# A change to a kernel

A Trainium2 kernel in raw Bass. Each change is traced through the code before it is run; then its result is given, and at the end why.

## The inputs

From the reference program:

~~~python
D_MODEL = 1024
BATCH = 1
SEQ = 512
DEPTH = 1
DEC_BATCH = 8
DEC_SEQ = 4
PAST_LEN = 2048
PAGE_SIZE = 128
HEAD_DIM = 64
N_MLSTM_HEADS = 8
N_NSA_HEADS = 8
N_KV_HEADS = 2
GQ = N_NSA_HEADS // N_KV_HEADS
MLSTM_W = N_MLSTM_HEADS * HEAD_DIM
NSA_W = N_NSA_HEADS * HEAD_DIM
MIX_WIDTH = MLSTM_W + NSA_W
KV_W = N_KV_HEADS * HEAD_DIM
MLSTM_CHUNK = 64
MLSTM_CONV = 4
CMP_BLOCK = 32
SEL_BLOCK = 64
SEL_TOPK = 16
WINDOW = 512
NSA_QBLOCK = 64
N_BUCKETS = 32
MAX_DISTANCE = 128
D_FF = 2688
FFN_CONV = 3
ALPHA = (2.0 * DEPTH) ** 0.25
BETA = (8.0 * DEPTH) ** -0.25
LN_EPS = 1e-5
IN_SIZES = (2 * MLSTM_W, MLSTM_W, MLSTM_W, N_MLSTM_HEADS, N_MLSTM_HEADS,
            NSA_W, KV_W, KV_W, KV_W, KV_W, KV_W, KV_W, 3 * N_NSA_HEADS)
IN_WIDTH = sum(IN_SIZES)
kernel_name = "hymba_mlstm_nsa_convffn_decode_step"
~~~

The reference program's inputs, by name, type and shape:

~~~text
x_prompt: float32 [1, 512, 1024]
x_sample: float32 [8, 4, 1024]
cache_nsa_kv: float32 [160, 128, 4, 2, 64]
cache_win_kv: float32 [8, 512, 2, 2, 64]
state_mlstm_c: float32 [8, 8, 64, 64]
state_mlstm_n: float32 [8, 8, 64]
state_mlstm_m: float32 [8, 8]
state_mlstm_conv: float32 [8, 3, 1024]
state_ffn_conv: float32 [8, 2, 5376]
page_table: int32 [8, 16]
w_in: float32 [1024, 3368]
b_in: float32 [3368]
mlstm_conv_w: float32 [4, 1024]
mlstm_conv_b: float32 [1024]
mlstm_norm_w: float32 [512]
nsa_pool_w: float32 [2, 32, 2]
rel_bias: float32 [32, 8]
w_out: float32 [1024, 1024]
ln1_w: float32 [1024]
ln1_b: float32 [1024]
w_up: float32 [1024, 5376]
b_up: float32 [5376]
ffn_conv_w: float32 [3, 5376]
ffn_conv_b: float32 [5376]
w_down: float32 [2688, 1024]
b_down: float32 [1024]
ln2_w: float32 [1024]
ln2_b: float32 [1024]
~~~

## The kernel

This version passes the check below. Parts that the changes do not touch are left out, as marked.

~~~python
import math
from contextlib import ExitStack
import numpy as np
import concourse.bass as bass
from concourse import mybir
F32 = mybir.dt.float32
F32R = mybir.dt.float32r
I32 = mybir.dt.int32
ALU = mybir.AluOpType
ACT = mybir.ActivationFunctionType
AX = mybir.AxisListType.X
D = 1024
KD = D // 128
T = 512
QT = T // 128
NB, TS = 8, 4
SG, GROUPS = 4, 2
ROWS = 32
NS = NB * TS
NT = T + NS
HALF = T // 2
H, HD = 8, 64
NG, GQ = 2, 4
ZT = 27
UP = 42
FT = UP // 2
# ... lines 27 to 31 left out
QUADS = PAGES // 4
SETS = 1 + QUADS
V_RING = 4
# ... lines 35 to 41 stand in the diff
WIN = 512
ALPHA = 2.0 ** 0.25
# ... lines 44 to 48 left out
Z_G, Z_NQ = 0, 1
Z_SK, Z_WK, Z_SV, Z_WV, Z_CK, Z_CV = 5, 6, 7, 8, 9, 10
Z_MQ, Z_MK, Z_MO, Z_MV = 11, 15, 19, 23
G_I, G_F, G_N = 0, 32, 64
def table(*widths):
    at, n = {}, 0
    for name, w in widths:
        at[name] = (n, w)
        n += w
# ... lines 58 to 64 stand in the diff
                  ("rowsel", 256))
NREL = 640
# ... lines 67 to 161 left out
def layer(nc, a):
    with ExitStack() as ctx:
        def sb(name, shape, dt=F32):
            return ctx.enter_context(nc.sbuf_tensor(name, shape, dt))
        def sem(name):
# ... lines 167 to 173 stand in the diff
                ("mixt", [128, KD, NT]),
                ("arena", [128, 11296]))]
        with ExitStack() as scope:
# ... lines 177 to 182 stand in the diff
        smem = sb("smem", [128, 2 * SCW])
        gfx = sb("gfx", [64, NT])
        gf = gfx[0:8, :]
        dsc = sb("dsc", [128, 1256])
# ... lines 187 to 195 left out
        s4 = sb("s4", [128, 32])
        var = sb("var", [128, 32])
        epsc = sb("epsc", [128, 1])
        sm = sb("sm", [128, 72])
        wpad = sb("wpad", [128, NG * (4 + 80 + 2 * CW)])
# ... lines 201 to 206 stand in the diff
            n, w = C128[name]
            return cst[:, n:n + w]
# ... lines 209 to 211 left out
        def vec(name, i, p0=0, p1=128):
            n = COL[name][0] + i
            return col[p0:p1, n:n + 1]
# ... lines 215 to 217 left out
        ident, causal, avg, ones = k128("ident"), k128("causal"), k128("avg"), k128("ones")
# ... lines 219 to 225 left out
        hm = dsc[:, 0:192].rearrange("p (n c) -> p n c", n=8)
        mc = dsc[:, 192:408].rearrange("p (n c) -> p n c", n=8)
# ... lines 228 to 234 stand in the diff
        rows = mixt[0:40, 0:4, :].rearrange("p k c -> p (k c)")[:, 0:2048].rearrange("p (s c) -> p s c", s=2)
        hc = zt[:, Z_MV:Z_MV + 4, :].rearrange("p k c -> p (k c)")[:, 0:2048].rearrange("p (j h d) -> p j h d", j=4, h=H)
# ... lines 237 to 239 left out
        def by_block(ap):
            return ap.rearrange("p (n c) -> p n c", c=128)
# ... lines 242 to 263 left out
        kcp = work[:, 3840:3856]
        mxs = work[:, 3856:3872].rearrange("p (n g) -> p n g", g=NG)
        den = work[:, 3872:3896]
        cmx = work[:, 3896:3904]
# ... lines 268 to 282 stand in the diff
        pages = arena[:, 8224:11296].rearrange("p (s c) -> p s c", s=PAGE_RING)
        vkey = arena[:, 8224:11296].rearrange("p (k s c) -> p k s c", k=6, s=SG)
        score = smem[:, :].rearrange("p (g c) -> p g c", g=GROUPS)
        pts = [k128("onehot")[:, 0:512], k128("maskw")]
# ... lines 287 to 299 left out
        st = sm[:, 40:56]
        gr = sm[:, 56:64]
        def wide(t, n=KD):
# ... lines 303 to 320 stand in the diff
        conv_done, silu_done = sem("conv_done"), sem("silu_done")
        dve_step, act_step, pool_step, pe_step = (sem(n) for n in ("dve_step", "act_step", "pool_step", "pe_step"))
        prep = sem("prep")
        stored = sem("stored")
        rel_sb, rel_out, tb_in = sem("rel_sb"), sem("rel_out"), sem("tb_in")
# ... lines 326 to 339 left out
        np_pv = sem("np_pv")
# ... lines 341 to 360 stand in the diff
        pg_used, nd_z, nd_qb, nd_pp, nd_pe = (sem(n) for n in ("pg_used", "nd_z", "nd_qb", "nd_pp", "nd_pe"))
# ... lines 362 to 375 left out
        def by_sequence(buf, n, width):
            at = buf.shape[2] - NB * width
            return buf[:, n % buf.shape[1], at:at + NB * width].rearrange("p (b t) -> p b t", b=NB)
        def bc(ap, n):
            return ap.unsqueeze(len(ap.shape)).broadcast_to(list(ap.shape) + [n])
# ... lines 381 to 383 left out
        I_OUT, I_UP, I_DOWN = ZT, ZT + KD, ZT + KD + UP
        def high(eng, out, src):
            return eng.activation(out, src, ACT.Copy)
        def low(eng, out, src, hi):
            return eng.tensor_tensor(out, src, hi.bitcast(F32), ALU.subtract)
# ... lines 389 to 452 left out
        def stream(eng, kind, part, issued, g, i, h):
            if h == 0 and g < GROUPS:
                done = ring_item(g, i, 1 if i < 0 else 3) + 1
# ... lines 456 to 475 left out
        def _(sp):
            def load_weights(i):
# ... lines 478 to 480 left out
                sp.dma_start(wring[:, i % RING, 0:width], w[n]).then_inc(w_land[i % RING], 16)
            for k in range(KD // 2):
                sp.dma_start(xt[:, 2 * k:2 * k + 2, :], a["xt"][:, 2 * k:2 * k + 2, :]).then_inc(xin[k], 16)
# ... lines 484 to 491 left out
            sp.wait_ge(consts, NCONST)
            for n in range(ZT):
# ... lines 494 to 497 left out
                if n == Z_CV + 2:
                    sp.wait_ge(z_dve, Z_CV)
                    sp.dma_start(a["out_zkv"], zt[:, Z_SK:Z_SK + 6, :]).then_inc(stored, 16)
                if n == Z_MO + 1:
                    sp.wait_ge(conv_done, 8)
# ... lines 503 to 508 stand in the diff
            sp.dma_start(ctv, a["ct"]).then_inc(sd_in, 16)
            sp.dma_start(ntv, a["nt"]).then_inc(sd_in, 16)
            sp.wait_ge(w_used, ZT)
            sp.dma_start(n0, a["n0"]).then_inc(sd_in, 16)
            for i in range(I_OUT, I_OUT + RING):
                load_weights(i)
            sp.wait_ge(ml_ce, QT)
            sp.dma_start(a["out_c_p"], carried[:, QT % 2]).then_inc(st_cp, 16)
            sp.wait_ge(sd_dve, 4)
            sp.dma_start(a["out_m_s"], s32[:, 24:32]).then_inc(stored, 16)
            sp.wait_ge(sd_cn, 4)
            sp.dma_start(a["out_c_s"], ctv).then_inc(st_cs, 16)
            sp.wait_ge(sd_end, 1)
            sp.dma_start(a["out_n_s"], n0).then_inc(st_n, 16)
            sp.wait_ge(sd_end, 2)
            sp.wait_ge(st_cs, 16)
            sp.wait_ge(stored, 64)
            sp.dma_start(a["out_win_s"], a["win"][:, TS:, :]).then_inc(stored, 16)
            sp.dma_start(hf, a["hf"]).then_inc(hist, 16)
            sp.wait_ge(np_mx, QT)
            for k in range(KD):
# ... lines 530 to 539 stand in the diff
                sp.wait_ge(s, 16)
        @block.gpsimd
        def _(pool):
# ... lines 543 to 590 left out
            for t in range(4):
                c3 = ctv[:, t, :].rearrange("p (b e) -> p b e", b=NB)
                pool.tensor_tensor(c3, c3, bc(scb[:, 8 * t:8 * t + 8], HD), ALU.mult).then_inc(sd_cm, 1)
            pool.wait_ge(st_cp, 16)
            pool.memset(scp, 0.0).then_inc(np_z, 1)
# ... lines 596 to 617 stand in the diff
                step(act, "act", ins)
            def constant(dst, name):
                act.dma_start(dst if name in ("ohp", "hm", "m0") else dst[tuple(slice(None) for _ in dst.shape)],
# ... lines 621 to 626 left out
            for k in range(KD):
                act.wait_ge(xin[k // 2], 16)
                high(act, arena_hi[:, k, :], xt[:, k, :]).then_inc(x_hi, 1)
# ... lines 630 to 633 left out
            def silu(n):
# ... lines 635 to 637 left out
                act.activation(zt[:, Z_MQ + n, T:NT].rearrange("p (b t) -> p b t", b=NB),
                               by_sequence(tq, n, 7)[:, :, 0:TS], ACT.Silu).then_inc(silu_done, 1)
            def conv_rows(m):
# ... lines 641 to 646 left out
                us = u[:, 515:571].rearrange("p (b t) -> p b t", b=NB)
# ... lines 648 to 652 left out
            def sigmoid_rows(n):
                if n == Z_G:
                    dst, src, b = gsig[:, :], q4[n % 2][G_N:G_N + 24], vec("b_in", n, G_N, G_N + 24)
                else:
                    dst, src, b = zt[:, n, :], q4[n % 2], vec("b_in", n)
# ... lines 658 to 683 left out
            def cmp_keys_t(p):
                t = bundle("cmp_keys", p)
                for g in range(NG):
                    q = slice(64 * g, 64 * g + 64)
                    for s in range(SG):
                        last = act.activation(kct[q, s].rearrange("p (u k c) -> p u k c", u=QUADS, k=4),
# ... lines 690 to 746 left out
            for n in range(ZT):
# ... lines 748 to 762 left out
                if n == Z_G:
                    act.wait_ge(g_pre, 1)
                    link(act.activation(lnb[:, :], gf, ACT.Abs))
                    link(act.activation(lnb[:, :], lnb[:, :], ACT.Exp, scale=-1.0))
# ... lines 767 to 774 stand in the diff
                for _, half in steps[2:]:
                    decode_half(*half)
            for i in range(QT + 1):
                n = 128 if i < QT else NS
                act.wait_ge(tok_t, 3 * i + 2)
                act.activation(tk[0:n, i, :], bank[5][0:n, :], ACT.Copy, scale=QS).then_inc(tok_k_ev, 1)
                act.wait_ge(tok_t, 3 * i + 3)
                act.activation(tkv[0:n, i, :, :].rearrange("p k c -> p (k c)"), bank[7][0:n, :],
                               ACT.Copy).then_inc(tok_k_ev, 1)
# ... lines 784 to 787 left out
            act.activation(var[:, :], var[:, :], ACT.Sqrt, bias=epsc[:, :], scale=1.0 / HD).then_inc(ml_sd, 1)
# ... lines 789 to 793 left out
            act.activation(at_sb, bank[4][0:32, 0:256], ACT.Copy).then_inc(sd_at, 1)
# ... lines 795 to 814 left out
            def probs_t(m):
# ... lines 816 to 818 left out
                for g in range(NG):
                    act.wait_ge(np_t, NG * m + g + 1)
                    act.activation(ptb[:, m % 2, g, 0:w], bank[4 + g][:, 0:w], ACT.Copy).then_inc(np_te, 1)
# ... lines 822 to 839 left out
            act.wait_ge(np_mx, QT)
# ... lines 841 to 847 stand in the diff
                act.wait_ge(ln_d, shifted_rows(base // KD, m))
                if m >= 2:
                    act.wait_ge(ln_a, (KD - 1) * (base // KD) + m - 1)
# ... lines 851 to 888 stand in the diff
                act.wait_ge(f_conv, 2 * i + 1)
                t = tf[:, 2 * i % 4, 0:560]
                act.activation(t, t, ACT.Gelu_apprx_tanh).then_inc(f_gelu, 1)
            def gated_hi(i):
                act.wait_ge(f_done, i + 1)
# ... lines 894 to 919 stand in the diff
                        gated_hi(n // 2 - 1)
            gated_hi(FT - 1)
            for m in range(KD):
                if m == 1:
                    shifted(1)
                    squared(KD, 0)
                for c in range(DOWN_PARTS):
                    i = I_DOWN + DOWN_PARTS * m + c
                    if i + 2 < len(ITEMS):
# ... lines 929 to 940 stand in the diff
                step(dve, "dve", ins)
            split_lo(dve, 0)
            for k in range(KD):
                dve.wait_ge(x_hi, k + 1)
                low(dve, xt_lo[:, k, :], xt[:, k, :], arena_hi[:, k, :]).then_inc(x_lo, 1)
# ... lines 946 to 969 left out
            def gates_in():
                dve.wait_ge(w_used, Z_G + 1)
                dve.wait_ge(gl_set, 2)
                for dst, p in ((gi, G_I), (gf, G_F)):
                    src, b = q4[Z_G % 2][p:p + 8], vec("b_in", Z_G, p, p + 8)
                    dve.tensor_scalar(dst[:, 0:T].rearrange("p (c t) -> p c t", c=2), src[:, :, 0:HALF], b, None, ALU.add)
                    last = dve.tensor_scalar(dst[:, T:NT], src[:, 1, HALF:HALF + NS], b, None, ALU.add)
# ... lines 977 to 1016 left out
            def sample_queries():
                dve.wait_ge(nd_z, 1)
                dve.wait_ge(z_dve, 4)
                for g in range(NG):
                    p = slice(64 * g, 64 * g + 64)
                    last = dve.tensor_copy(qb[p, :, 16 * g:16 * g + 16].rearrange("p b (j q) -> p b j q", j=GQ),
# ... lines 1023 to 1102 left out
            def to_mix(p):
                dve.wait_ge(nd_o, 2 * p + 2)
                for h in range(NG):
                    q = slice(64 * h, 64 * h + 64)
                    last = dve.tensor_copy(mixd[q, p].rearrange("p j (s q) -> p s j q", s=SG),
# ... lines 1108 to 1330 left out
            for t in range(4):
                last = dve.scalar_tensor_tensor(out=mixt[:, t, T:NT], in0=bank[4][:, 32 * t:32 * t + 32],
# ... lines 1333 to 1404 left out
            for k in range(KD):
                dve.wait_ge(m_hi, k + 1)
                low(dve, mixt_lo[:, k, :], mixt[:, k, :], arena_hi[:, k, :]).then_inc(m_lo, 1)
            def residual(base, m):
                t = xt[:, m, :]
                if base == 0:
                    if m == 0:
                        dve.wait_ge(xin2, 16 * KD)
# ... lines 1413 to 1420 stand in the diff
                dve.wait_ge(w_used, I_OUT + m + 1 if base == 0 else I_DOWN + DOWN_PARTS * (m + 1))
                t = xt[:, m, :]
                t2, p = t[:, 0:T].rearrange("p (c t) -> p c t", c=2), q4[m % 2]
                if base == 0 and m == 0:
                    dve.scalar_tensor_tensor(out=t2, in0=t2, scalar=ALPHA, in1=p[:, :, 0:HALF], op0=ALU.mult, op1=ALU.add)
                    dve.scalar_tensor_tensor(out=t[:, T:NT], in0=t[:, T:NT], scalar=ALPHA, in1=p[:, 1, HALF:HALF + NS],
                                             op0=ALU.mult, op1=ALU.add).then_inc(ln_d, 1)
                else:
# ... lines 1429 to 1470 stand in the diff
                residual(0, m)
                added(0, m)
# ... lines 1473 to 1480 stand in the diff
            def gate(i):
                dve.wait_ge(f_gelu, i + 1)
                dve.wait_ge(f_conv, 2 * i + 2)
                t1, t2 = tf[:, 2 * i % 4, :], tf[:, (2 * i + 1) % 4, :]
                s1, s2 = (by_sequence(tf, n, 6)[:, :, 0:TS] for n in (2 * i, 2 * i + 1))
                dve.tensor_tensor(zt[:, i, 0:T], t1[:, 0:T], t2[:, 0:T], ALU.mult)
# ... lines 1487 to 1526 stand in the diff
                    gate(n // 2 - 1)
                    if n >= 4:
                        gated_lo(n // 2 - 2)
# ... lines 1530 to 1538 stand in the diff
                    if i + 2 < len(ITEMS):
                        split_lo(dve, i + 2)
                added(KD, m)
# ... lines 1542 to 1556 stand in the diff
                for c in range(parts):
                    i = first + c
                    pe.wait_ge(w_lo, i + 1)
                    for k in range(kt):
                        kk = c * kt + k
                        if split is not None:
                            pe.wait_ge(split, kk + 1)
                        wh = whi[:, i % 2, 128 * k:128 * k + 128]
                        wl = wring_r[:, i % RING, 128 * k:128 * k + 128]
                        end = kk == parts * kt - 1
                        for n, (w, x) in enumerate(((wh, hi(kk)), (wh, lo(kk)), (wl, hi(kk)))):
                            pe.matmul(out[:, 0, 0:HALF], w, x[:, 0:HALF], start=(kk == 0 and n == 0),
                                      stop=(end and n == 2))
                            mm = pe.matmul(out[:, 1, 0:width - HALF], w, x[:, HALF:width],
                                           start=(kk == 0 and n == 0), stop=(end and n == 2))
                        if k == kt - 1:
                            mm.then_inc(w_used, 1)
                        for at, what, args in between:
                            if at == kk:
                                what(*args)
            def by_k(t):
                return lambda k: t[:, k, :]
# ... lines 1579 to 1592 left out
            def copied(*name):
# ... lines 1594 to 1957 left out
            def output(i, h, v, probs, start=False, stop=False):
                p, j = slice(64 * (h // 4), 64 * (h // 4) + 64), h % 4
                return pe.matmul(bank[6][p, 128 * j:128 * j + 128], v, probs, start=start, stop=stop,
                                 skip_group_check=True)
# ... lines 1962 to 2012 left out
                        cmp_transposed(i + 1)
# ... lines 2014 to 2026 stand in the diff
                if m >= 3:
                    pe.wait_ge(ln_d, shifted_rows(0, m - 2))
                project(q4[m % 2], I_OUT + m, 1, by_k(arena_hi), by_k(mixt_lo), KD, m_lo if m == 0 else None,
                        [(3, first_mean, (0,))] if m == 1 else ())
            def down_tile(m):
                if m == 2:
                    pe.wait_ge(ln_d, unshifted(1))
                elif m >= 3:
                    pe.wait_ge(ln_d, shifted_rows(1, m - 2))
                else:
                    pe.wait_ge(f_u, UP - 1 + m)
# ... lines 2038 to 2042 left out
            for n in range(UP):
# ... lines 2044 to 2064 stand in the diff
    qk, v, o, i, f, nq = start[0:6]
    gates = [-1] * 128
# ... lines 2067 to 2138 left out
def kernel(**inputs):
# ... lines 2140 to 2158 left out
    fc = o["fconv"].transpose(1, 0, 2).reshape(-1, 18)[inv]
# ... lines 2160 to 2167 left out
~~~

## The check

Each version is built for the chip and then run in the instruction-level simulator with its race detector on. The run must end, and the outputs must be finite and agree with the reference within bounds. A version can fail by a data race, a semaphore race, a deadlock, NaN or inf, wrong values, a read of memory that it has not written, or a refusal by the build. The simulator fills memory that was never written with NaN and refuses most reads of bytes that still belong to an earlier tile.

## Change 1, to the kernel above

~~~diff
--- before.py
+++ after.py
@@ -35,7 +35,6 @@
 FIRST, TAIL = 5, 21
 CW = 44
 PAIRS, LAG = QT * 2 * GQ, 2
-RAW, POOLED = 5, 6
 SCW = PAST + NB * TS
 POOL_PAGES = 160
 NBLK, TOPK = 32, 16
@@ -58,7 +57,6 @@
     return at, n
 COL, NCOL = table(("b_in", ZT), ("mconv_w", 32), ("mconv_b", 8), ("norm_w", 4), ("ln1_w", 8), ("ln1_b", 8),
                   ("b_up", UP), ("fconv_w", 3 * UP), ("fconv_b", UP), ("b_down", 8), ("ln2_w", 8), ("ln2_b", 8))
-LAST_ORDER = (0, 6, 1, 2, 7, 3, 4, 5)
 C128, NC128 = table(("ident", 128), ("causal", 128), ("avg", 128), ("ones", 128), ("hblk", 8), ("onehot", 580),
                       ("maskw", 512), ("maskn", 64), ("jsum", 128), ("headmask", 8), ("kvmask", 2))
 C32, NC32 = table(("trib", 32), ("selend", 32), ("selb", 8), ("bm", 8), ("maskb", 32),
@@ -167,7 +165,7 @@
             return ctx.enter_context(nc.semaphore(name))
         def large(suffix, dt):
             return [(name + suffix, shape, dt) for name, shape in (
-                ("xt", [128, KD, NT]),
+                ("xt", [128, KD, NT + 2]),
                 ("zt", [128, ZT, NT]),
                 ("wring", [128, RING, 1024]),
                 ("whi", [128, 2, 1024]),
@@ -177,6 +175,8 @@
             xt_r, zt_r, wring_r, whi, mixt_r, arena_r = (
                 scope.enter_context(nc.sbuf_tensor(*t)) for t in large("_r", F32R))
         xt, zt, wring, whi_f, mixt, arena = (sb(*t) for t in large("", F32))
+        raw_lo, work = xt_r, xt[:, :, :].rearrange("p k c -> p (k c)")
+        xt_r, xt = (t[:, :, 0:NT] for t in (xt_r, xt))
         cst = sb("cst", [128, NC128])
         c32 = sb("c32", [32, NC32])
         col = sb("col", [128, NCOL])
@@ -201,6 +201,7 @@
         relp = sb("relp", [128, 136])
         ptab = sb("ptab", [1, 128], I32)
         relrow = nc.dram_tensor("relrow", (H, 128, NREL), F32, kind="Internal")
+        relone = nc.dram_tensor("relone", (H, NREL), F32, kind="Internal")
         q4 = [ctx.enter_context(nc.psum_tensor(f"q{i}", [128, 2, 512], F32)) for i in range(4)]
         bank = [q4[i // 2][:, i % 2, :] for i in range(8)]
         def k128(name):
@@ -228,7 +229,6 @@
         ohp = smem[0:32, 2700:2700 + 2 * NREL]
         ctv = smem[:, 0:2048].rearrange("p (c n) -> p c n", c=4)
         vexp = smem[0:32, 2048:4096].rearrange("p (s c) -> p s c", s=4)
-        work = xt[:, :, :].rearrange("p k c -> p (k c)")
         comb = work[:, 0:520].rearrange("p (q t e) -> p q t e", q=2, t=4)
         sq = work[:, 520:1032].rearrange("p (h d) -> p h d", h=H)
         carried = work[:, 1040:1560].rearrange("p (s t e) -> p s t e", s=2, t=4)
@@ -268,15 +268,16 @@
         gsc = work[:, 3904:3912]
         dens = den[:, 8:].rearrange("p (n g) -> p n g", g=NG)
         shift, total, squares, sq_m = (smem[:, NT * n:NT * n + NT] for n in range(4))
-        mean, rstd = arena[:, 6000:6000 + NT], arena[:, 6600:6600 + NT]
-        scaled = [arena[:, 7200 + 600 * n:7200 + 600 * n + NT] for n in range(2)]
+        mean, rstd = dsc[:, 0:NT], dsc[:, NT:2 * NT]
+        spare = cst[:, C128["onehot"][0]:]
+        scaled = [spare[:, 600 * n:600 * n + NT] for n in range(2)]
         tf = smem[:, 0:2248].rearrange("p (s c) -> p s c", s=4)
         hf = smem[:, 2248:2248 + 672].rearrange("p (n c) -> p n c", n=UP)
         fc = smem[:, 2920:2920 + 756].rearrange("p (n c) -> p n c", n=UP)
         uf = zt[:, 21:27, :].rearrange("p k c -> p (k c)")[:, 0:2248].rearrange("p (s c) -> p s c", s=4)
         s32 = whi_f[0:32, 1, 864:1024]
         sc8 = sb("sc8", [8, 8])
-        rowsum = sb("rowsum", [128, 2, 2])
+        rowsum, tok5 = sm[:, 40:42], sm[:, 44:49]
         sw, biasw, ptw = arena[:, 4352:4896], arena[:, 4896:5408], arena[:, 5408:5920]
         qb = arena[:, 5920:6176].rearrange("p (b m) -> p b m", b=NB)
         vring = arena[:, 6176:8224].rearrange("p (k s c) -> p k s c", k=V_RING, s=SG)
@@ -303,18 +304,18 @@
             return t[:, 0:n * NT].rearrange("p (k c) -> p k c", k=n)
         xt_lo, mixt_lo, zt_lo = xt_r, mixt_r, zt_r
         arena_hi = wide(arena_r)
-        x1_hi = mixt_lo
-        f_hi_arena = wide(arena_r, FT - 1)
+        raw_hi = arena_r[:, 12 * NT:12 * NT + KD * (NT + 2)].rearrange("p (k c) -> p k c", k=KD)
+        f_hi_arena = wide(arena_r, 12)
         f_hi_last = zt_r[:, 21:27, :].rearrange("p k c -> p (k c)")[:, 2256:2256 + NT]
-        raw_hi, raw_lo = (zt_r[:, :, :].rearrange("p k c -> p (k c)")[:, n:n + KD * (NT + 2)]
-                          .rearrange("p (k c) -> p k c", k=KD) for n in (3 * NT, 3 * NT + KD * (NT + 2)))
         def f_hi_of(i):
-            return f_hi_arena[:, i, :] if i < FT - 1 else f_hi_last
+            if i < KD:
+                return mixt_r[:, i, :]
+            return f_hi_arena[:, i - KD, :] if i < FT - 1 else f_hi_last
         consts = sem("consts")
         xin = [sem(f"x_part{k}") for k in range(KD // 2)]
         w_hi, w_lo = sem("w_hi"), sem("w_lo")
         x_hi, x_lo, m_hi, m_lo = sem("x_hi"), sem("x_lo"), sem("m_hi"), sem("m_lo")
-        y_hi, y_lo, f_hi, f_lo = sem("y_hi"), sem("y_lo"), sem("f_hi"), sem("f_lo")
+        f_hi, f_lo = sem("f_hi"), sem("f_lo")
         w_land = [sem(f"w_land{i}") for i in range(RING)]
         w_used = sem("w_used")
         z_act, z_dve = sem("z_act"), sem("z_dve")
@@ -341,20 +342,21 @@
         st_cp, st_n, st_cs = sem("st_cp"), sem("st_n"), sem("st_cs")
         np_mx = sem("np_mx")
         xin2, hist = sem("xin2"), sem("hist")
-        ln_d, ln_q, ln_a, ln_y, ln_nd, ln_np = (sem(n) for n in ("ln_d", "ln_q", "ln_a", "ln_y", "ln_nd", "ln_np"))
+        ln_d, ln_q, ln_a, ln_y, ln_u = (sem(n) for n in ("ln_d", "ln_q", "ln_a", "ln_y", "ln_u"))
         ln_pe, ln_act, ln_dve = sem("ln_pe"), sem("ln_act"), sem("ln_dve")
         rw_hi, rw_lo, rw_u = sem("rw_hi"), sem("rw_lo"), sem("rw_u")
+        f_u, f_one, f_conv, f_gelu, f_done, f_last = (sem(n) for n in (
+            "f_u", "f_one", "f_conv", "f_gelu", "f_done", "f_last"))
         def unshifted(n):
             return (KD + 1) * n + 1
         def shifted_rows(n, m):
             return (KD + 1) * n + m + 2
-        MEANS = {"first": 1, "all": 2, "squares": 3}
-        STEPS = {"shift": 1, "mean2": 2, "mean": 3, "root": 4}
-        def summed(n, what):
-            return 3 * n + MEANS[what]
-        def stat(n, what):
-            return 4 * n + STEPS[what]
-        f_u, f_conv, f_gelu, f_done = (sem(n) for n in ("f_u", "f_conv", "f_gelu", "f_done"))
+        PE_STAT = {"first": 1, "mean": 2, "tokens": 3, "spread": 4}
+        ACT_STAT = {"shift": 1, "root": 2, "copied": 3}
+        def pe_stat(n, what):
+            return 4 * n + PE_STAT[what]
+        def act_stat(n, what):
+            return 3 * n + ACT_STAT[what]
         pg_land = [sem(f"pg_land{i}") for i in range(PAGE_RING)]
         v_land = [sem(f"v_land{i}") for i in range(V_RING)]
         wv_land = sem("wv_land")
@@ -503,6 +505,8 @@
                     sp.dma_start(a["out_mconv"], mc).then_inc(stored, 16)
                     sp.dma_start(a["out_m_p"], lnb[:, T - 1:T]).then_inc(stored, 16)
             sp.wait_ge(rel_out, 16)
+            sp.dma_start(relrow.ap(), relone.ap().unsqueeze(1).broadcast_to([H, 128, NREL])).then_inc(rel_out, 16)
+            sp.wait_ge(rel_out, 32)
             sp.wait_ge(nd_mx, GROUPS)
             shifted = bass.AP(tensor=relrow, offset=127, ap=[[NREL - 1, 128], [128 * NREL, H], [1, 512]])
             sp.dma_start(tb, shifted).then_inc(tb_in, 16)
@@ -530,10 +534,10 @@
                 sp.dma_start(xt[:, k, :], a["xt"][:, k, :]).then_inc(xin2, 16)
             for i in range(I_OUT + RING, len(ITEMS)):
                 load_weights(i)
-            sp.wait_ge(f_conv, UP)
+            sp.wait_ge(f_last, UP)
             sp.dma_start(a["out_fconv"], fc).then_inc(stored, 16)
-            for n, m in enumerate(LAST_ORDER):
-                sp.wait_ge(ln_y, KD + n + 1)
+            for m in range(KD):
+                sp.wait_ge(ln_y, m + 1)
                 sp.dma_start(a["out_y"][:, m, :], xt[:, m, :]).then_inc(stored, 16)
             sp.wait_ge(stored, 16 * (6 + KD))
             for s in (st_cp, st_n, st_cs):
@@ -596,22 +600,11 @@
             pool.wait_ge(np_mx, QT)
             pool.wait_ge(hist, 16)
             pool.memset(uf[:, :, 0:2], 0.0).then_inc(prep, 1)
-            def centred(m):
-                pool.tensor_tensor(xt[:, m, :], xt[:, m, :], mean, ALU.subtract).then_inc(ln_np, 1)
-            def unit(at, m):
-                pool.wait_ge(ln_np, at)
-                pool.tensor_tensor(xt[:, m, :], xt[:, m, :], rstd, ALU.mult).then_inc(ln_np, 1)
-            pool.wait_ge(ln_act, stat(0, "mean"))
-            pool.wait_ge(ln_dve, 2)
-            for m in range(POOLED):
-                centred(m)
-                unit(2 * m + 1, m)
-            pool.wait_ge(ln_act, stat(1, "mean"))
-            for m in range(POOLED, KD):
-                centred(m)
-            pool.wait_ge(ln_dve, 4)
-            for m in range(POOLED, KD):
-                unit(POOLED + m + 1, m)
+            for n in range(UP):
+                pool.wait_ge(f_u, n + 1)
+                pool.tensor_copy(fc[:, n, 0:2], uf[:, n % 4, 512:514])
+                pool.tensor_copy(fc[:, n, 2:18].rearrange("p (b t) -> p b t", b=NB),
+                                 by_sequence(uf, n, 6)[:, :, 4:6]).then_inc(f_last, 1)
         @block.scalar
         def _(act):
             def link(ins):
@@ -767,8 +760,7 @@
                     act.activation(lnb[:, :], lnb[:, :], ACT.Ln, bias=1.0).then_inc(g_ln, 1)
                 if n == 4:
                     act.wait_ge(rel_sb, 1)
-                    act.dma_start(relrow.ap(), ohp[0:8, NREL:2 * NREL].unsqueeze(1).broadcast_to([8, 128, NREL])) \
-                        .then_inc(rel_out, 16)
+                    act.dma_start(relone.ap(), ohp[0:8, NREL:2 * NREL]).then_inc(rel_out, 16)
                     act.wait_ge(g_col, 1)
                     act.activation(emp[:, 0:32], gcol[:, 32:64], ACT.Exp, scale=-1.0)
                     act.activation(emp[:, 64:160], emp[:, 64:160], ACT.Exp).then_inc(g_em, 1)
@@ -841,7 +833,7 @@
             for k in range(KD):
                 high(act, arena_hi[:, k, :], mixt[:, k, :]).then_inc(m_hi, 1)
             def shifted(n):
-                act.wait_ge(ln_pe, summed(n, "first"))
+                act.wait_ge(ln_pe, pe_stat(n, "first"))
                 act.activation(shift[:, 0:T].rearrange("p (c t) -> p c t", c=2), q4[2][:, :, 0:HALF], ACT.Copy, scale=float(KD))
                 act.activation(shift[:, T:NT], q4[2][:, 1, HALF:HALF + NS], ACT.Copy, scale=float(KD)).then_inc(ln_act, 1)
             def squared(base, m):
@@ -851,38 +843,20 @@
                 act.activation(squares if m == 0 else sq_m, xt[:, m, :], ACT.Square).then_inc(ln_q, 1)
             def raw_high(m):
                 act.activation(raw_hi[:, m, 0:NT], xt[:, m, :], ACT.Identity, scale=vec("ln1_w", m)).then_inc(rw_hi, 1)
-            def statistics(n):
-                act.wait_ge(ln_pe, summed(n, "all"))
-                act.activation(shift[:, 0:T].rearrange("p (c t) -> p c t", c=2), q4[2][:, :, 0:HALF], ACT.Square)
-                act.activation(shift[:, T:NT], q4[2][:, 1, HALF:HALF + NS], ACT.Square).then_inc(ln_act, 1)
-                act.activation(mean[:, 0:T].rearrange("p (c t) -> p c t", c=2), q4[2][:, :, 0:HALF], ACT.Copy)
-                act.activation(mean[:, T:NT], q4[2][:, 1, HALF:HALF + NS], ACT.Copy).then_inc(ln_act, 1)
+            def root(n):
                 act.wait_ge(ln_dve, 2 * n + 1)
-                act.activation(rstd, rstd, ACT.Sqrt, bias=epsc[:, :]).then_inc(ln_act, 1)
-            def affine(n, w, b, m, done, at):
-                act.wait_ge(done, at)
-                act.activation(xt[:, m, :], xt[:, m, :], ACT.Identity, bias=vec(b, m), scale=vec(w, m)).then_inc(ln_y, 1)
-            def affine_high(m):
-                affine(m, "ln1_w", "ln1_b", m, *((ln_np, 2 * m + 2) if m < POOLED else (ln_nd, m - POOLED + 1)))
-                act.wait_ge(ln_y, m + 1)
-                high(act, x1_hi[:, m, :], xt[:, m, :]).then_inc(y_hi, 1)
+                act.activation(tok5[:, :], tok5[:, :], ACT.Sqrt, bias=epsc[:, :]).then_inc(ln_act, 1)
             for m in range(KD):
                 if m == 1:
                     shifted(0)
                     squared(0, 0)
-                    ones_w, ones_b = (col[:, COL[name][0]:COL[name][0] + KD] for name in ("ln1_w", "ln1_b"))
-                    high(act, raw_hi[:, :, NT], ones_w)
-                    high(act, raw_hi[:, :, NT + 1], ones_b).then_inc(rw_hi, 1)
                     raw_high(0)
+                    high(act, raw_hi[:, :, NT], col[:, COL["ln1_w"][0]:COL["ln1_w"][0] + KD])
+                    high(act, raw_hi[:, :, NT + 1], col[:, COL["ln1_b"][0]:COL["ln1_b"][0] + KD]).then_inc(rw_hi, 1)
                 split_hi(act, I_OUT + m + 2)
                 if m >= 1:
-                    if m == KD - 1:
-                        act.wait_ge(ln_d, shifted_rows(0, m))
-                        raw_high(m)
-                        squared(0, m)
-                    else:
-                        squared(0, m)
-                        raw_high(m)
+                    squared(0, m)
+                    raw_high(m)
             act.wait_ge(hist, 16)
             act.wait_ge(prep, 4)
             def gelu(i):
@@ -894,26 +868,31 @@
                 high(act, f_hi_of(i), zt[:, i, :]).then_inc(f_hi, 1)
             for n in range(UP):
                 if n == 0:
-                    statistics(0)
+                    root(0)
                 split_hi(act, I_UP + n + 2)
+                act.activation(rowsum[:, n % 2:n % 2 + 1], q4[n % 2][:, 1, HALF + NS + 1:HALF + NS + 2], ACT.Identity,
+                               bias=vec("b_up", n))
+                if n == 0:
+                    act.wait_ge(ln_pe, pe_stat(0, "mean"))
+                    act.activation(mean[:, 0:T].rearrange("p (c t) -> p c t", c=2), q4[2][:, :, 0:HALF], ACT.Copy)
+                    act.activation(mean[:, T:NT], q4[2][:, 1, HALF:HALF + NS], ACT.Copy)
+                    act.wait_ge(ln_pe, pe_stat(0, "spread"))
+                    act.activation(rstd[:, 0:T], bank[6], ACT.Copy)
+                    act.activation(rstd[:, T:NT], bank[7][:, 0:NS], ACT.Copy).then_inc(ln_act, 1)
                 if n >= 4:
                     act.wait_ge(f_conv, n - 3)
-                u = uf[:, n % 4, :]
+                    act.wait_ge(f_last, n - 3)
+                    act.wait_ge(f_done, (n - 4) // 2 + 1)
+                u, b, t = uf[:, n % 4, :], rowsum[:, n % 2:n % 2 + 1], scaled[n % 2]
                 us = by_sequence(uf, n, 6)
-                act.activation(us[:, :, 0:2], hf[:, n, :].rearrange("p (b t) -> p b t", b=NB), ACT.Copy)
-                if n < RAW:
-                    act.wait_ge(rw_u, n + 1)
-                    b, t = rowsum[:, n % 2, 1:2], scaled[n % 2]
-                    act.activation(u[:, 2:514], t[:, 0:T], ACT.Identity, bias=b)
-                    act.activation(us[:, :, 2:6], t[:, T:NT].rearrange("p (b t) -> p b t", b=NB), ACT.Identity,
-                                   bias=b).then_inc(f_u, 1)
-                else:
-                    act.activation(u[:, 2:514].rearrange("p (c t) -> p c t", c=2), q4[n % 2][:, :, 0:HALF],
-                                   ACT.Identity, bias=vec("b_up", n))
-                    act.activation(us[:, :, 2:6], q4[n % 2][:, 1, HALF:HALF + NS].rearrange("p (b t) -> p b t", b=NB),
-                                   ACT.Identity, bias=vec("b_up", n)).then_inc(f_u, 1)
-                for m in {1: (0, 1), 2: (2, 3), 3: (4, 5, 6, 7)}.get(n, ()):
-                    affine_high(m)
+                link(act.activation(us[:, :, 0:2], hf[:, n, :].rearrange("p (b t) -> p b t", b=NB), ACT.Copy))
+                act.wait_ge(rw_u, n + 1)
+                act.activation(u[:, 2:514], t[:, 0:T], ACT.Identity, bias=b, scale=-1.0)
+                act.activation(us[:, :, 2:6], t[:, T:NT].rearrange("p (b t) -> p b t", b=NB), ACT.Identity,
+                               bias=b, scale=-1.0).then_inc(f_u, 1)
+                act.wait_ge(f_u, n + 1)
+                act.activation(tf[:, n % 4, 0:560], u[:, 0:560], ACT.Identity, bias=vec("fconv_b", n),
+                               scale=vec("fconv_w", n)).then_inc(f_one, 1)
                 if n % 2 == 1:
                     gelu(n // 2)
                     if n >= 3:
@@ -929,12 +908,12 @@
                         split_hi(act, i + 2)
                 if m >= 1:
                     squared(KD, m)
-            statistics(1)
-            for n, m in enumerate(LAST_ORDER):
-                if m < POOLED:
-                    affine(n, "ln2_w", "ln2_b", m, ln_nd, KD - POOLED + m + 1)
-                else:
-                    affine(n, "ln2_w", "ln2_b", m, ln_np, 2 * POOLED + m - POOLED + 3)
+            act.activation(s4[:, 0:1], epsc[:, :], ACT.Sqrt)
+            root(1)
+            for m in range(KD):
+                act.wait_ge(ln_u, m + 1)
+                act.activation(xt[:, m, :], xt[:, m, :], ACT.Identity, bias=vec("ln2_b", m),
+                               scale=vec("ln2_w", m)).then_inc(ln_y, 1)
         @block.vector
         def _(dve):
             def link(ins):
@@ -1413,8 +1392,11 @@
                     else:
                         link(dve.scalar_tensor_tensor(out=t, in0=t, scalar=ALPHA, in1=shift, op0=ALU.mult, op1=ALU.subtract))
                 else:
-                    link(dve.tensor_tensor(t, xt_lo[:, m, :].bitcast(F32), x1_hi[:, m, :].bitcast(F32), ALU.add))
-                    link(dve.tensor_scalar(t, t, ALPHA, vec("b_down", m), ALU.mult, ALU.add))
+                    link(dve.tensor_tensor(t, raw_lo[:, m, 0:NT].bitcast(F32), raw_hi[:, m, 0:NT].bitcast(F32), ALU.add))
+                    link(dve.tensor_tensor(t, t, rstd, ALU.mult))
+                    link(dve.scalar_tensor_tensor(out=t, in0=mean, scalar=vec("ln1_w", m), in1=t, op0=ALU.mult,
+                                                  op1=ALU.subtract))
+                    link(dve.tensor_scalar(t, t, -ALPHA, var[:, m:m + 1], ALU.mult, ALU.add))
                     if m >= 1:
                         link(dve.tensor_tensor(t, t, shift, ALU.subtract))
             def added(base, m):
@@ -1429,42 +1411,39 @@
                     dve.tensor_tensor(t2, t2, p[:, :, 0:HALF], ALU.add)
                     dve.tensor_tensor(t[:, T:NT], t[:, T:NT], p[:, 1, HALF:HALF + NS], ALU.add).then_inc(ln_d, 1)
             def first_shifted(base):
-                dve.wait_ge(ln_act, stat(base // KD, "shift"))
+                dve.wait_ge(ln_act, act_stat(base // KD, "shift"))
                 dve.wait_ge(ln_d, unshifted(base // KD))
                 dve.tensor_tensor(xt[:, 0, :], xt[:, 0, :], shift, ALU.subtract).then_inc(ln_d, 1)
             def sums(base, m):
                 dve.wait_ge(ln_d, shifted_rows(base // KD, m))
-                link(dve.tensor_tensor(total, xt[:, 0, :] if m == 1 else total, xt[:, m, :], ALU.add))
+                link(dve.tensor_tensor(total, total, xt[:, m, :], ALU.add))
             def sums_of_squares(base, m):
                 dve.wait_ge(ln_q, base + m + 1)
                 dve.tensor_tensor(squares, squares, sq_m, ALU.add).then_inc(ln_a, 1)
                 dve.wait_ge(ln_a, (KD - 1) * (base // KD) + m)
             def raw_low(m):
-                dve.wait_ge(rw_hi, m + 2)
+                dve.wait_ge(rw_hi, m + 1 if m == 0 else m + 2)
                 dve.scalar_tensor_tensor(out=raw_lo[:, m, 0:NT], in0=xt[:, m, :], scalar=vec("ln1_w", m),
                                          in1=raw_hi[:, m, 0:NT].bitcast(F32), op0=ALU.mult,
                                          op1=ALU.subtract).then_inc(rw_lo, 1)
             def variance(n):
-                dve.wait_ge(ln_act, stat(n, "mean2"))
-                dve.wait_ge(ln_pe, summed(n, "squares"))
-                dve.tensor_tensor(rstd[:, 0:T].rearrange("p (c t) -> p c t", c=2), q4[3][:, :, 0:HALF],
-                                  shift[:, 0:T].rearrange("p (c t) -> p c t", c=2), ALU.subtract)
-                dve.tensor_tensor(rstd[:, T:NT], q4[3][:, 1, HALF:HALF + NS], shift[:, T:NT], ALU.subtract).then_inc(ln_dve, 1)
+                dve.wait_ge(ln_pe, pe_stat(n, "tokens"))
+                link(dve.tensor_copy(var[:, 8:13], bank[6][:, 0:5]))
+                link(dve.tensor_tensor(var[:, 8:13], var[:, 8:13], var[:, 8:13], ALU.mult))
+                dve.tensor_tensor(tok5[:, :], bank[7][:, 0:5], var[:, 8:13], ALU.subtract).then_inc(ln_dve, 1)
             def inverse(n):
-                dve.wait_ge(ln_act, stat(n, "root"))
-                dve.reciprocal(rstd, rstd).then_inc(ln_dve, 1)
-                dve.wait_ge(ln_dve, 2 * n + 2)
-            def centred(m):
-                return dve.tensor_tensor(xt[:, m, :], xt[:, m, :], mean, ALU.subtract)
-            def unit(m):
-                dve.tensor_tensor(xt[:, m, :], xt[:, m, :], rstd, ALU.mult).then_inc(ln_nd, 1)
-            def normalised_low(m):
-                dve.wait_ge(y_hi, m + 1)
-                low(dve, xt_lo[:, m, :], xt[:, m, :], x1_hi[:, m, :]).then_inc(y_lo, 1)
+                dve.wait_ge(ln_act, act_stat(n, "root"))
+                link(dve.reciprocal(tok5[:, :], tok5[:, :]))
+                dg = scaled[0]
+                dve.tensor_tensor(by_block(dg[:, 0:T]), ident.unsqueeze(1).broadcast_to([128, 4, 128]),
+                                  bc(tok5[:, 0:4], 128), ALU.mult)
+                dve.tensor_tensor(dg[:, T:NT], ident[:, 128 - NS:128], tok5[:, 4:5].broadcast_to([128, NS]),
+                                  ALU.mult).then_inc(ln_dve, 1)
             for m in range(KD):
                 if m == 1:
                     first_shifted(0)
-                    dve.wait_ge(rw_hi, 1)
+                    link(dve.tensor_copy(total, xt[:, 0, :]))
+                    dve.wait_ge(rw_hi, 2)
                     for c, name in ((NT, "ln1_w"), (NT + 1, "ln1_b")):
                         low(dve, raw_lo[:, :, c], col[:, COL[name][0]:COL[name][0] + KD], raw_hi[:, :, c])
                     raw_low(0)
@@ -1473,8 +1452,8 @@
                 split_lo(dve, I_OUT + m + 2)
                 if m >= 1:
                     sums(0, m)
+                    sums_of_squares(0, m)
                     raw_low(m)
-                    sums_of_squares(0, m)
             def gated_lo(i):
                 dve.wait_ge(f_hi, i + 1)
                 low(dve, zt_lo[:, i, :], zt[:, i, :], f_hi_of(i)).then_inc(f_lo, 1)
@@ -1487,40 +1466,29 @@
                 dve.tensor_tensor(zt[:, i, T:NT].rearrange("p (b t) -> p b t", b=NB), s1, s2,
                                   ALU.mult).then_inc(f_done, 1)
             def scaled_rows(n):
-                p, r, t = q4[n % 2], rowsum[:, n % 2, :], scaled[n % 2]
+                p, t = q4[n % 2], scaled[n % 2]
                 dve.wait_ge(w_used, I_UP + n + 1)
+                if n == 0:
+                    dve.wait_ge(ln_act, act_stat(0, "copied"))
                 if n >= 2:
                     dve.wait_ge(f_u, n - 1)
-                dve.tensor_scalar(r[:, 0:1], p[:, 1, HALF + NS:HALF + NS + 1], -1.0, None, ALU.mult)
-                link(dve.tensor_scalar(r[:, 1:2], p[:, 1, HALF + NS + 1:HALF + NS + 2], vec("b_up", n), None, ALU.add))
+                c1 = p[:, 1, HALF + NS:HALF + NS + 1]
                 dve.scalar_tensor_tensor(out=t[:, 0:T].rearrange("p (c t) -> p c t", c=2),
-                                         in0=mean[:, 0:T].rearrange("p (c t) -> p c t", c=2), scalar=r[:, 0:1],
-                                         in1=p[:, :, 0:HALF], op0=ALU.mult, op1=ALU.add)
-                link(dve.scalar_tensor_tensor(out=t[:, T:NT], in0=mean[:, T:NT], scalar=r[:, 0:1],
-                                              in1=p[:, 1, HALF:HALF + NS], op0=ALU.mult, op1=ALU.add))
+                                         in0=mean[:, 0:T].rearrange("p (c t) -> p c t", c=2), scalar=c1,
+                                         in1=p[:, :, 0:HALF], op0=ALU.mult, op1=ALU.subtract)
+                link(dve.scalar_tensor_tensor(out=t[:, T:NT], in0=mean[:, T:NT], scalar=c1,
+                                              in1=p[:, 1, HALF:HALF + NS], op0=ALU.mult, op1=ALU.subtract))
                 dve.tensor_tensor(t, t, rstd, ALU.mult).then_inc(rw_u, 1)
             for n in range(UP):
                 if n == 0:
                     variance(0)
                     inverse(0)
-                    dve.wait_ge(ln_act, stat(0, "mean"))
-                for m in {4: (6, 7)}.get(n, ()):
-                    normalised_low(m)
                 split_lo(dve, I_UP + n + 2)
-                if n < RAW:
-                    scaled_rows(n)
-                for m in {0: (6,), 1: (7,)}.get(n, ()):
-                    link(centred(m))
-                    unit(m)
-                for m in {2: (0, 1), 3: (2, 3, 4, 5)}.get(n, ()):
-                    normalised_low(m)
-                dve.wait_ge(f_u, n + 1)
+                scaled_rows(n)
+                dve.wait_ge(f_one, n + 1)
                 u, t = uf[:, n % 4, :], tf[:, n % 4, 0:560]
-                link(dve.tensor_scalar(t, u[:, 0:560], vec("fconv_w", n), vec("fconv_b", n), ALU.mult, ALU.add))
                 link(dve.scalar_tensor_tensor(out=t, in0=u[:, 1:561], scalar=vec("fconv_w", UP + n),
                                               in1=t, op0=ALU.mult, op1=ALU.add))
-                dve.tensor_copy(fc[:, n, 0:2], u[:, 512:514])
-                dve.tensor_copy(fc[:, n, 2:18].rearrange("p (b t) -> p b t", b=NB), by_sequence(uf, n, 6)[:, :, 4:6])
                 dve.scalar_tensor_tensor(out=t, in0=u[:, 2:562], scalar=vec("fconv_w", 2 * UP + n),
                                          in1=t, op0=ALU.mult, op1=ALU.add).then_inc(f_conv, 1)
                 if n % 2 == 0 and n >= 2:
@@ -1530,9 +1498,13 @@
             gate(FT - 1)
             gated_lo(FT - 2)
             gated_lo(FT - 1)
+            dve.tensor_scalar(var[:, 0:8], col[:, COL["ln1_b"][0]:COL["ln1_b"][0] + KD], ALPHA, None, ALU.mult)
+            link(dve.tensor_tensor(mean, mean, rstd, ALU.mult))
+            link(dve.tensor_tensor(var[:, 0:8], var[:, 0:8], col[:, COL["b_down"][0]:COL["b_down"][0] + KD], ALU.add))
             for m in range(KD):
                 if m == 1:
                     first_shifted(KD)
+                    link(dve.tensor_copy(total, xt[:, 0, :]))
                 residual(KD, m)
                 for c in range(DOWN_PARTS):
                     i = I_DOWN + DOWN_PARTS * m + c
@@ -1542,15 +1514,21 @@
                 if 1 <= m < KD - 1:
                     sums(KD, m)
                     sums_of_squares(KD, m)
-            dve.wait_ge(ln_act, stat(1, "mean"))
-            for m in (0, 1):
-                link(centred(m))
+            def centred(m):
+                dve.tensor_tensor(xt[:, m, 0:T].rearrange("p (c t) -> p c t", c=2),
+                                  xt[:, m, 0:T].rearrange("p (c t) -> p c t", c=2), q4[2][:, :, 0:HALF], ALU.subtract)
+                link(dve.tensor_tensor(xt[:, m, T:NT], xt[:, m, T:NT], q4[2][:, 1, HALF:HALF + NS], ALU.subtract))
+            dve.wait_ge(ln_pe, pe_stat(1, "mean"))
+            centred(0)
             variance(1)
-            for m in range(2, POOLED):
-                link(centred(m))
+            centred(1)
             inverse(1)
-            for m in range(POOLED):
-                unit(m)
+            for m in range(2, KD):
+                centred(m)
+            dve.wait_ge(ln_pe, pe_stat(1, "spread"))
+            for m in range(KD):
+                dve.tensor_tensor(xt[:, m, 0:T], xt[:, m, 0:T], bank[6], ALU.mult)
+                dve.tensor_tensor(xt[:, m, T:NT], xt[:, m, T:NT], bank[7][:, 0:NS], ALU.mult).then_inc(ln_u, 1)
         @block.tensor
         def _(pe):
             def project(out, first, parts, hi, lo, kt, split=None, between=(), width=NT):
@@ -2014,13 +1992,23 @@
             def average(src, out, first=True, last=True):
                 pe.matmul(out[:, 0, 0:HALF], avg, src[:, 0:HALF], start=first, stop=last)
                 return pe.matmul(out[:, 1, 0:HALF + NS], avg, src[:, HALF:NT], start=first, stop=last)
+            def token_means(src, out, first=True, last=True):
+                for j, t in enumerate((0, 128, 256, 384, NT - 128)):
+                    mm = pe.matmul(out[:, j:j + 1], src[:, t:t + 128], avg[:, 0:1], start=(first and j == 0), stop=last,
+                                   skip_group_check=True)
+                return mm
             def first_mean(n):
                 pe.wait_ge(ln_d, unshifted(n))
                 average(xt[:, 0, :], q4[2]).then_inc(ln_pe, 1)
             def means():
                 pe.wait_ge(ln_a, KD - 1)
+                token_means(total, bank[6])
                 average(total, q4[2]).then_inc(ln_pe, 1)
-                average(squares, q4[3]).then_inc(ln_pe, 1)
+                token_means(squares, bank[7]).then_inc(ln_pe, 1)
+            def spread(n):
+                pe.wait_ge(ln_dve, 2 * n + 2)
+                pe.matmul(bank[6], ones, scaled[0][:, 0:T], start=True, stop=True)
+                pe.matmul(bank[7][:, 0:NS], ones, scaled[0][:, T:NT], start=True, stop=True).then_inc(ln_pe, 1)
             def out_tile(m):
                 if m == 2:
                     pe.wait_ge(ln_d, unshifted(0))
@@ -2044,21 +2032,21 @@
                 if n < 2:
                     pe.wait_ge(ln_d, shifted_rows(0, KD - 2 + n))
                 else:
-                    pe.wait_ge(rw_u if n - 2 < RAW else f_u, n - 1)
-                if n < RAW:
-                    project(q4[n % 2], I_UP + n, 1, by_k(raw_hi), by_k(raw_lo), KD, rw_lo if n == 0 else None,
-                            [(5, means, ())] if n == 0 else (), NT + 2)
-                else:
-                    project(q4[n % 2], I_UP + n, 1, by_k(x1_hi), by_k(xt_lo), KD, y_lo if n == RAW else None)
+                    pe.wait_ge(f_u, n - 1)
+                project(q4[n % 2], I_UP + n, 1, by_k(raw_hi), by_k(raw_lo), KD, rw_lo if n == 0 else None,
+                        {0: [(4, means, ())], 1: [(2, spread, (0,))]}.get(n, ()), NT + 2)
             for m in range(KD):
                 down_tile(m)
             pe.wait_ge(ln_a, 2 * KD - 3)
             average(total, q4[2], last=False)
+            token_means(total, bank[6], last=False)
+            token_means(squares, bank[7], last=False)
             pe.wait_ge(ln_d, shifted_rows(1, KD - 1))
             average(xt[:, KD - 1, :], q4[2], first=False).then_inc(ln_pe, 1)
-            average(squares, q4[3], last=False)
+            token_means(xt[:, KD - 1, :], bank[6], first=False)
             pe.wait_ge(ln_q, 2 * KD)
-            average(sq_m, q4[3], first=False).then_inc(ln_pe, 1)
+            token_means(sq_m, bank[7], first=False).then_inc(ln_pe, 1)
+            spread(1)
 def feature_columns():
     groups = [2 * 512, 512, 512, 8, 8, 512] + [128] * 6 + [24]
     start = np.cumsum([0] + groups)
~~~

### Trace

1. Diff inventory, in order.
- Constants RAW, POOLED and LAST_ORDER go.
- xt gets NT+2 = 546 columns. `raw_lo` is the full xt_r, `work` is the flat full xt, and xt/xt_r become 544-column views.
- DRAM `relone` is added.
- mean/rstd move to dsc 0:1088, scaled to cst from "onehot", rowsum/tok5 into sm.
- raw_hi moves to arena_r from 6528. f_hi 0..7 go to mixt_r, 8..19 to arena_r, 20 to zt.
- Semaphores: y_*, ln_nd and ln_np leave; ln_u, f_one and f_last arrive. ln_pe has 4 steps per norm, ln_act 3.
- SP does the relrow broadcast and stores y in order. Pool copies fc.
- ACT does root, rowsum, mean/rstd copies and the first conv tap. DVE does per-token variance, a diagonal and scaled_rows for all 42 tiles.
- PE adds token_means and spread, and projects all tiles from raw.

2. Space. xt grows by 8*2*4 = 64 bytes and rowsum frees 16. raw_hi spans 6528 to 6528+8*546 = 10896, under 11296. f_hi_arena has 12 rows and ends at 6528, exactly where raw_hi begins. The cst tail is 580+512+64+128+8+2 = 1294; scaled ends at 1144 and jsum starts at 1156. ident, avg and ones lie before it. dsc needs 1088 of 1256.

3. Does in-place raw_lo destroy xt too early? The `_r` scope closes before the F32 tensors of the same shapes are allocated, so xt_r lies on xt. raw_low(m) overwrites xt[m]. Readers of xt[m] are sums (earlier on DVE), squared (ACT, ln_q waited by sums_of_squares for m>=1), raw_high (rw_hi m+2) and, for m=0, first_mean (before ln_act 1). For m=0, squared(0,0) precedes raw_high(0) and both column splits on ACT, a strict FIFO; `dve.wait_ge(rw_hi, 2)` waits for the last of them. `total` now copies xt[0] before raw_low(0). All readers are covered.

4. ln_d in the first norm: added(0) gives 1, first_shifted 2, m=1 gives 3, m=7 gives 9. PE n=0 waits 8 and n=1 waits 9, so q4[0] and q4[1] are free.

5. ln_pe: first 1, average(total) 2, token_means(squares) 3, spread 4; then 5, 6, 7, 8. ln_act: shift 1, root 2, copied 3, shift 4, root 5. ln_dve: 1, 2, 3, 4. Every printed wait matches these values.

6. Does spread(0) deadlock? PE n=0 runs means at kk=4, needing ln_a 7, all from the out loop. DVE variance(0) follows ln_pe 3, ACT root(0) follows ln_dve 1, inverse(0) gives ln_dve 2. PE n=1 needs split item I_UP+1, done at m=7 of the out loop, then runs spread at kk=2. ACT n=0 needs w_used of tile 0, then ln_pe 4. DVE then waits copied = 3. There is no cycle.

7. Values of token_means: column j is src[:, t:t+128].T @ avg[:,0]. With j=4, t=416, so tokens 512..543 land on partitions 96..127, matched by `ident[:, 128 - NS:128]`. start only at j=0 clears the bank's bits; columns 1..4 find them clear and overwrite, as the Trainium skill's PSUM accumulation rule states. At the end, first=False adds to set bits. ones.T @ diagonal gives each token's rstd on all partitions. Banks 6 and 7 are rewritten only after ln_dve 2 or 4, when DVE has read them.

8. scaled[0] holds the diagonal for PE. scaled_rows(0) overwrites it only after `act_stat(0, "copied")`, which follows spread. From n=2, `f_u` n-1 frees each slot.

9. Algebra: t = (mean*c1 - p)*rstd, and ACT forms -t + (c2 + b_up), which is right. The residual is -ALPHA*(w*mean*rstd - raw*rstd) + ALPHA*b1 + b_down, which is right with mean premultiplied. `var` 0:8 and 8:13 are disjoint. raw_hi survives since f_hi no longer reaches it.

10. c1 is a PSUM pointer scalar beside the PSUM tensor p. The Trainium skill's PSUM page limits VectorE to one PSUM tensor input and does not count pointer scalars. It is legal.

11. rowsum: is the bias read stale on ACT? The linked us copy and `rw_u` stand between write and read. For the PSUM read itself, split_hi(I_UP+n+2) reuses tile n's whi slot, and the former non-raw tiles read q4 straight after the same call; its body is left out.

12. ACT reads q4[n%2] bank column 289 for rowsum while DVE scaled_rows reads that bank. At n=0 `copied` orders them. At n=1 both follow w_used and nothing printed orders the two: DVE's split_lo presumably follows split_hi, but rowsum comes after split_hi. The Trainium skill's PSUM page counts simultaneous ACT and DVE reads of one bank and quadrant as a collision. Neither access writes, so no data hazard exists; whether the check's race detector objects to two reads is not shown. DVE also has a split of a weight tile to do first, while ACT's read is one column, so actual overlap is unlikely. This stays the main risk.

13. uf and tf rings, n=4: ACT waits f_conv 1, f_last 1, f_done 1. gate(0) runs at the end of DVE n=2 after gelu(0) at ACT n=1. n=6 waits f_done 2: gate(1), DVE n=4, needing gelu(1) at ACT n=3. n=41 waits f_done 19: gate(18), DVE n=38. No cycle. tf[0] overwrites shift and part of total, but ACT has already waited ln_pe 4. u[:, 0:560] is fully written: zeros 0:2, tokens 2:514, sequences 514:562.

14. Pool fc: each pair follows f_u n+1; SP waits f_last 42. f_hi in mixt_r starts at ACT n=3, long after the out projection.

15. relone: ACT raises rel_out to 16, SP waits it, issues the broadcast, waits 32, then reads relrow. The increments are ordered. The DRAM views have equal shapes [8,128,640].

16. Tail: centred(0) follows ln_pe 6, which needs ln_a 13 and so squared(KD,0). centred(7) comes after ln_pe 7, so PE is done with xt[7]. The products read bank 6/7 after ln_pe 8. ln_y goes 1..8 in the order SP stores; stored still totals 16*(6+8).

17. Earlier users of dsc, sm and the cst tail are partly left out; the printed late code shows none after np_mx. Forecast: a pass. The riskiest new access is the in-place raw_lo, closed by `dve.wait_ge(rw_hi, m + 1 if m == 0 else m + 2)` with the ln_q wait. The remaining doubt is the unordered read pair of step 12, which would surface as a bank conflict.

Verdict before the run: it passes the check (chance of passing: 72 in 100).

### Result

The version failed with a data race.

~~~text
RaceCondition: Single-core race (core 0)
READ(xt) without proper synchronization with prior op WRITE(xt) which is DVE instruction #681, but this READ is only synchronized with DVE instructions through #679.
Prior Instruction I-7326 : DVE TensorTensor wait:S[ln_d]>=1 out=[dt.float32@xt_set:[[4368, 128], [1, 544]]] in=[dt.float32@xt_set:[[4368, 128], [1, 544]], dt.float32@smem_set:[[4160, 128], [1, 544]]] op=AluOpType.subtract  update:S[ln_d]++1
Current Instruction I-7327 : DVE TensorCopy out=[dt.float32@smem_set+544:[[4160, 128], [1, 544]]] in=[dt.float32@xt_set:[[4368, 128], [1, 544]]]  update:S[dve_step]++1
Prior Instruction Traceback:
  File 
~~~

## Trying a fix

The message names a DVE read of xt columns 0 to 543 whose earlier DVE write is not known to have finished. I-7326 is the subtract in `first_shifted`, which raises ln_d; I-7327 is the new `link(dve.tensor_copy(total, xt[:, 0, :]))`. Its `wait:S[ln_d]>=1` fits `unshifted(0)`, so this is the first norm. A link waits after its own instruction, not before it, and the subtract is not linked. Before the change `sums` read xt[0] only after `shifted_rows(base // KD, m)`. Step 3 checks that the copy precedes `raw_low(0)` but not that it follows the subtract. The copy after `first_shifted(KD)` has the same slip. A repair can wait for the subtract's increment: ln_d 2 in the first norm, 11 in the second. One wait at the end of `first_shifted` serves both calls; `shifted_rows(n, 0)` gives exactly 2 and 11. The traceback is cut after "File".

~~~diff
--- before.py
+++ after.py
@@ -1415,4 +1415,5 @@
                 dve.wait_ge(ln_d, unshifted(base // KD))
                 dve.tensor_tensor(xt[:, 0, :], xt[:, 0, :], shift, ALU.subtract).then_inc(ln_d, 1)
+                dve.wait_ge(ln_d, shifted_rows(base // KD, 0))
             def sums(base, m):
                 dve.wait_ge(ln_d, shifted_rows(base // KD, m))
~~~

DVE now waits for its own subtract before either copy reads xt[0]. The counts are reached by that subtract: 1 then 2, and 10 then 11. The increment comes from an instruction already issued, so no deadlock or space cost arises. The later linked copies and the `rw_hi` waits cover the in-place raw_lo writes. What remains is a fault that this one hid, chiefly the ACT and DVE reads of one PSUM bank and left-out users of moved buffers. Chance of passing: 71 in 100.

The patched version failed with a data race.

~~~text
PsumBankConflict: PSUM bank conflict (core 0): DVE READ(q1) and the earlier Activation READ(q1) both use PSUM bank 3, partitions 0-31, and nothing orders them: the earlier instruction is Activation instruction #398 and engine DVE is only synchronized with Activation instructions through #397. Two engines may not access one 2048-byte PSUM bank within the same 32-partition quadrant at the same time, reads included and whether or not their bytes overlap (here partitions 0-127 on Activation and 0-127 on DVE): the bank is one single-ported RAM per partition and the hardware does not arbitrate. On trn2 the NEFF runs to completion and NRT reports TRAINIUM_NC_ERROR_TYPE_PSUM_COLLISION (NRT_EXEC_COMPLETED_WITH_ERR, code 1004), a colliding read can return corrupted data and a colliding Activation or DVE write is mostly dropped; measured for every pairing of a PE write, an Activation read or write and a DVE read or write in one block, clean across quadrants and across banks. Order the two with a semaphore wait, or put them on different banks. (neuron-cc's scheduler fences such pairs, in a pass 
~~~

### A second try, on top of the first

The first fault is gone; another that it hid now shows, the one step 12 left open. Bank 3 is `q4[1][:, 1, :]`. The earlier read is, by its bank and place, ACT's new `rowsum` activation at n=1, and the DVE read belongs to `scaled_rows(1)`. DVE is synchronized only through Activation #397, likely the split it already waited for, while the read is #398. Both reads follow the tile's matmuls and `f_u` comes too late to part them; at n=0 `copied` does. Step 12 wrongly let harmless bytes and unlikely overlap decide: the Trainium skill's PSUM page counts two reads as a collision. The change set it off by moving this read from DVE to ACT. A repair that keeps the two reads on two engines and in one bank must order each tile's pair, banks 1 and 3 in turn. A count raised by the activation and awaited by `scaled_rows` keeps the work on ACT. The message is cut after "in a pass".

~~~diff
--- before.py
+++ after.py
@@ -348,4 +348,5 @@
         f_u, f_one, f_conv, f_gelu, f_done, f_last = (sem(n) for n in (
             "f_u", "f_one", "f_conv", "f_gelu", "f_done", "f_last"))
+        f_bias = sem("f_bias")
         def unshifted(n):
             return (KD + 1) * n + 1
@@ -872,5 +873,5 @@
                 split_hi(act, I_UP + n + 2)
                 act.activation(rowsum[:, n % 2:n % 2 + 1], q4[n % 2][:, 1, HALF + NS + 1:HALF + NS + 2], ACT.Identity,
-                               bias=vec("b_up", n))
+                               bias=vec("b_up", n)).then_inc(f_bias, 1)
                 if n == 0:
                     act.wait_ge(ln_pe, pe_stat(0, "mean"))
@@ -1470,4 +1471,5 @@
                 p, t = q4[n % 2], scaled[n % 2]
                 dve.wait_ge(w_used, I_UP + n + 1)
+                dve.wait_ge(f_bias, n + 1)
                 if n == 0:
                     dve.wait_ge(ln_act, act_stat(0, "copied"))
~~~

`f_bias` n+1 puts ACT's column read before every DVE read of tile n. ACT reaches that read needing nothing from `scaled_rows(n)`: its gelu and gated_hi waits of tile n-1 rest on DVE tiles up to n-1, so no cycle forms. Four semaphores left and three came, so a fourth restores the old count. In banks 6 and 7 the reads of `variance(0)` and ACT's rstd copies are parted by ln_dve and ln_pe. Left-out users of moved buffers remain the risk. Chance of passing: 77 in 100.

The patched version passed the check.

The passing run confirms the two waits together and the order argument for `f_bias`; it was not run on a chip. The second message had already shown that the wait in `first_shifted` ends the first race in the first norm; no run left that wait out in the second norm alone or tested `f_bias` alone. The patch cures both faults. It gives up only the overlap of ACT's column read with `scaled_rows`; forming `rowsum` on DVE, as before the change, was another place. That #397 is the split was a guess at left-out lines.

## Why change 1 failed

The first message applies the deciding rule, and the Trainium skill's VectorE page states it: program order on one engine, DRAIN included, does not make a read-after-write safe. Before the change the wait at the head of `sums(0, 1)` protected this read. That page measured stale columns where a `tensor_copy` of only the tail directly follows its writer. This copy takes the whole row, so that measurement does not show which values a chip would put in `total`; it was not run there.

The second fault has another rule: two engines may not access one PSUM bank in the same quadrant at the same time, reads included, so such a pair needs an order even where nothing is written. Before the change DVE read that column itself, inside `scaled_rows`, so ACT had no read to collide with it.

The trace in hindsight. Step 3 went wrong. It wrote "`total` now copies xt[0] before raw_low(0). All readers are covered" after checking only that readers precede the later overwrite. The copy was never checked against the write just before it. Step 16 passed over the same pair in the second norm, after `first_shifted(KD)`.

Step 12 found a real pair and named tile 1, which fits the bank that the second message reports; the message names no tile. It left the pair open because neither access writes and overlap seemed unlikely. Its words "so no data hazard exists" are false: the message and the PSUM page both say that colliding reads can return wrong data. Neither closes it: the rule that the step itself cites counts read against read, so the missing order was reason enough to forecast a failure. The patched version supplies that order with `f_bias`.

To carry over. When a change adds a DVE read or moves one ahead of a wait, look at the DVE write of the same bytes just before it and name the wait that covers that write's completion. A `link` on the reader does not. When it moves a PSUM read to another engine, name the wait, or chain of waits, that orders it against the other engines' accesses to the same bank and quadrant, reads included.
